# A change to a kernel

A Trainium2 kernel in raw Bass. Each change is traced through the code before it is run; then its result is given, and at the end why.

## The inputs

From the reference program:

~~~python
D_MODEL = 1024
BATCH = 1
SEQ = 512
DEPTH = 2
HEAD_DIM = 64
ROPE_DIMS = HEAD_DIM // 4
ROPE_THETA = 500000.0
Q_BLOCK = 128
CONV_W = 3
CONV_WIDTH = 512
DIFF_HEADS = 4
DIFF_V_DIM = 2 * HEAD_DIM
NSA_HEADS = 8
NSA_GROUPS = 2
NSA_HPG = NSA_HEADS // NSA_GROUPS
CMP_BLOCK = 32
CMP_STRIDE = 16
SEL_BLOCK = 64
SEL_TOPK = 16
N_LOCAL_SEL = 2
WINDOW = 512
PHI_HIDDEN = 128
BRANCH_WIDTH = 512
N_BRANCHES = 3
D_FF = 2816
ALPHA = (2 * DEPTH) ** 0.25
BETA = (8 * DEPTH) ** -0.25
LN_EPS = 1e-5
NEG = -1e30
BIG = 1e30
COL_SIZES = (CONV_WIDTH, CONV_WIDTH, CONV_WIDTH,
             DIFF_HEADS * 2 * HEAD_DIM, DIFF_HEADS * 2 * HEAD_DIM, DIFF_HEADS * DIFF_V_DIM,
             NSA_HEADS * HEAD_DIM, 6 * NSA_GROUPS * HEAD_DIM, N_BRANCHES * NSA_HEADS,
             N_BRANCHES * D_MODEL)
D_IN = sum(COL_SIZES)
SPLIT_POINTS = tuple(int(c) for c in np.cumsum(COL_SIZES)[:-1])
GRID_W = 64
CTX_LEN = 256
EPS = 1e-6
NEG_2 = -1e30
FOURIER_WIDTH = D_MODEL // 2
NA_KH = 8
def setup_inputs(seed=0):
    out = dict(first_inputs(seed))
    for name, value in second_inputs(seed + 1).items():
        if name != "x":
            out[name + "_2"] = value
    return out
def setup_inputs(seed=0):
    import zlib
    import numpy as np
    out = dict(_drawn_inputs(seed))
    spreads = {}
    factors = {'diff_lambda': 6.265,
     'diff_subln': 8.0,
     'nsa_cmp_pos': 7.435,
     'ffn_conv_b': 5.475,
     'ada_b_2': 2.976,
     'norm1_g_2': 8.0,
     'norm2_g_2': 6.324,
     'ev_q_norm_2': 8.0,
     'ev_k_norm_2': 8.0,
     'ev_sink_2': 8.0,
     'od_q_norm_2': 8.0,
     'od_k_norm_2': 8.0,
     'od_rel_bias_2': 25.041}
    for name, (base, spread) in spreads.items():
        noise = np.random.default_rng([zlib.crc32(name.encode()), seed]).standard_normal(out[name].shape)
        drawn = base * np.exp(spread * noise) if base else spread * noise
        out[name] = __import__('jax').numpy.asarray(drawn.astype(out[name].dtype))
    for name, factor in factors.items():
        out[name] = (out[name] * factor).astype(out[name].dtype)
    return out
~~~

## The kernel

This version passes the check below. Parts that the changes do not touch are left out, as marked.

~~~python
import math
from contextlib import ExitStack
import numpy as np
import concourse.bass as bass
from concourse import mybir
F32 = mybir.dt.float32
F32R = mybir.dt.float32r
ALU = mybir.AluOpType
ACT = mybir.ActivationFunctionType
AX = mybir.AxisListType
P = 128
D = 1024
S = 512
# ... lines 14 to 18 left out
PW = 2048
# ... lines 20 to 24 left out
NCMP = 31
LAM_INIT = [0.8 - 0.6 * math.exp(-0.3 * l) for l in range(DEPTH)]
def panel_plan():
# ... lines 28 to 32 left out
    def add(tag, width, fn):
        plan.append((tag, width, fn))
    ada = [(l, q) for l in range(DEPTH) for q in range(48)]
    def add_ada(n=1):
        for _ in range(n):
# ... lines 38 to 43 left out
    for l in range(DEPTH):
        for part, c0 in (("dq", 1536), ("dk", 2048), ("dv", 2560)):
# ... lines 46 to 72 left out
        for br in range(3):
            for mp in range(4):
# ... lines 75 to 79 left out
                c0 = 4376 + br * D + mp * 256
# ... lines 81 to 158 left out
    after = np.where(p[None, :] <= p[:, None], f(0), f(NEG)).astype(f)
# ... lines 160 to 184 left out
def grid_columns():
# ... lines 186 to 188 left out
    for i in (0, 1, 3):
        kc = np.concatenate([tiles[i], tiles[(i + 1) % 4]])
        out.append((p % 8, 16 * i + p // 8, np.tile(rows, 32), np.repeat(kc, 8)))
    return out
def grid_bias(rel):
    out = []
    for qr, qc, kr, kc in grid_columns():
        c0 = np.clip(qc - 8, 0, 48)[:, None]
# ... lines 197 to 199 left out
    return np.concatenate(out, axis=2)
# ... lines 201 to 243 left out
        self.free = []
class Ring:
    def __init__(self, banks):
        self.banks = banks
        self.n = 0
    def next(self):
        b = self.banks[self.n % len(self.banks)]
        self.n += 1
        return b
# ... lines 253 to 260 left out
        self.after = {}
# ... lines 262 to 273 left out
M0 = 17800
def build(nc, wts, cst1, cst2, big, par, crow, lamb, xin, xT, ctxT, relb, out):
# ... lines 276 to 282 left out
    with ctx:
        def sem(name):
            return ctx.enter_context(nc.semaphore(name))
        def buf(name, shape, off, dt=F32):
            n = int(np.prod(shape[1:]))
            assert off + n <= 53200 and off % 8 == 0, (name, off, n)
            return nc.alloc_sbuf_tensor_at(name, shape, dt, offset=BASE + 4 * off).ap()
        ps = ctx.enter_context(nc.psum_tensor("ps", [P, 8, 512], F32))
        banks = [Bank(ps[:, b, :]) for b in range(8)]
        lanes = {e: Lane(sem("done_" + e)) for e in ("pe", "act", "dve", "pool")}
        order = []
        def add(kind, **fields):
            u = Rec(fields, kind=kind, id=len(order))
            order.append(u)
            return u
        def PE(u):
            return "pe", u.id
# ... lines 300 to 312 left out
        NRAW, NLT, NHL = 2, 2, 2
        RAW = [buf(f"raw{i}", [P, PW], i * PW) for i in range(NRAW)]
        LT = [buf(f"lt{i}", [P, 1024], 2 * PW + i * 1024) for i in range(NLT)]
# ... lines 316 to 346 left out
        hook = {"gen": None, "rate": 12}
        def later(queue, wait, fn):
            queue.append((tick[0] + wait, fn))
# ... lines 350 to 366 left out
        def step():
            tick[0] += 1
            run_later(turns, 1)
            run_later(lows, 1)
            run_later(small, 4)
            run_later(light, 1)
            if tick[0] * hook["rate"] // 12 > (tick[0] - 1) * hook["rate"] // 12:
                bg()
# ... lines 375 to 380 left out
        for n, (tag, w, _) in enumerate(plan):
# ... lines 382 to 422 left out
        def get(tag, k):
            while plan[st["at"]][0][0] == "ada" and tag[0] != "ada":
                _, l_, q_ = plan[st["at"]][0]
# ... lines 426 to 429 left out
            kind, r, _ = place[n]
# ... lines 431 to 456 left out
        def dense(out_, sh, sl, mh, ml, first, last, end, x, weights=None, free=()):
            return PE(add("dense", out=out_, sh=sh, sl=sl, mh=mh, ml=ml, first=first, last=last, end=end,
                          weights=weights, x=list(x), free=list(free)))
        def split(src, h, l, came, free=()):
            return DVE(add("split", src=src, h=h, l=l, came=list(came), free=[t for t in free if t]))
        def evac(dst, src, came, func=None, scale=1.0, bias=0.0, free=()):
            return ACT_(add("evac", dst=dst, src=src, func=func or ACT.Copy, scale=scale, bias=bias, came=list(came), free=list(free)))
# ... lines 464 to 505 left out
        def fence(*extra, stores=True):
            w = now() + ([stored[0]] if stored[0] and stores else []) + list(extra)
            add("fence", all=w)
            return w
# ... lines 510 to 518 left out
        XX = buf("xx", [P, 8, S], M0 + 8192)
        XC = buf("xc", [P, 8, C], M0 + 12288)
# ... lines 521 to 531 left out
        x_ks = [split(X0[:, k, :], XHb[:, k, :], XLb[:, k, :], [(s_xk[k // 2], 16)]) for k in range(8)]
        x_ready = x_ks[7]
        mod_ready = [None, None]
        GR, AT = Ring(banks[0:3]), Ring(banks[5:7])
        FR = Ring(banks[0:7])
# ... lines 537 to 541 left out
        cb_t = evac(CB[:, :, :], CB[:, :, :], [(s_cb, 16)], ACT.Silu)
# ... lines 543 to 554 left out
        def mix(l):
# ... lines 556 to 565 left out
            NQ = buf(f"nq{l}", [P, 4, S], z0 + 6144)
# ... lines 567 to 572 left out
            PB = buf(f"pb{l}", [P, 2048], z0 + 10504)
            PTB = [buf(f"ptb{l}{i}", [P, 1024], z0 + 12552 + 1024 * i) for i in range(2)]
# ... lines 575 to 580 left out
            fw = fence(stores=False)
# ... lines 582 to 584 left out
            LB = PB[:, 0:256]
# ... lines 586 to 588 left out
            def rope(b, dst, key, then=None, scale=1.0):
                run_later(turns, force=True)
                a = evac(tmp, b.ap, [b.w], scale=scale, free=tmp_free[0])
                b.free = [a]
                def turn():
                    b2 = GR.next()
# ... lines 595 to 600 left out
            def rope_chunks(tag, dst):
                for h in range(2):
                    p = get(((tag, h), l), 8)
                    for m, r in enumerate(both_chunks(p, 8, XH, XL, TOK, GR, x_ks, (tag, h) == ("dq", 0))):
                        rope(r[0], dst[:, 2 * h + m, :], tag, scale=SCALE if tag in ("dq", "nq") else 1.0)
            def tm_tile(p, i, width, ring=GR):
                b = ring.next()
                for k in range(8):
# ... lines 609 to 611 left out
                    step()
# ... lines 613 to 615 left out
            for h in range(2):
                p = get((("dv", h), l), 8)
                for i in range(4):
                    b, t = tm_tile(p, i, 256)
                    dv_t = evac(DV[:, i, h * 256:h * 256 + 256], b.ap[:, 0:256], [t])
# ... lines 621 to 623 left out
            a = evac(LAM[:, 2:4], LAM[:, 0:2], [DVE(u)], ACT.Exp)
# ... lines 625 to 630 left out
            def kp_add(w_, src, came):
                b = GR.next()
# ... lines 633 to 635 left out
            def phi_panel(w_, half):
                b = banks[7]
                p = get((("phi", w_, half), l), 8)
                for j in range(8):
                    jj = half * 8 + j
                    def one_(j=j, jj=jj):
                        u = add("phi", out=b.ap[:, 0:2 * NCMP], w=p.v[:, j, :], x=KP[w_][:, jj, :, :].rearrange("p g n -> p (g n)"),
                                first=jj == 0, last=jj == 15, weights=p.w, kp=kp_t[w_], free=b.free if jj == 0 else [], end=j == 7)
                        if j == 7:
                            p.done(PE(u))
                            if half == 1:
                                second_layer(w_, b, PE(u))
                    later(small, 2 if half == 0 else 0, one_)
            def second_layer(w_, b, t):
                a = evac(HG[:, w_ * 64:w_ * 64 + 2 * NCMP], b.ap[:, 0:2 * NCMP], [t], ACT.Gelu)
                h_ = [HG[:, w_ * 64 + g * NCMP:w_ * 64 + g * NCMP + NCMP] for g in range(2)]
                if w_ == 0:
                    u = add("phi2", parts=[(b.ap[g * 64:g * 64 + 64, 0:NCMP], Q(("w2k", l)), h_[g]) for g in range(2)], came=a)
                    cc_t[0] = evac(KCP[:, 0:NCMP], b.ap[:, 0:NCMP], [PE(u)])
                else:
                    u = add("phi2", parts=[(b.ap[0:NCMP, 64 * g:64 * g + 64], h_[g], Q(("w2v", l))) for g in range(2)], came=a)
                    cc_t[0] = evac(VCP[0:NCMP, :], b.ap[0:NCMP, 0:P], [PE(u)])
                b.free = [cc_t[0]]
            y_t = {}
            OBK = banks[7]
            SA = banks[3:5]
            SA[0].free = SA[0].free + SA[1].free
            ptf, of = [[], []], [[]]
            turn_no, strip, held = [0], [0, PB, PBY[0], PBY[1]], []
            ng_t = [None]
            vs_t = [None]
            def room(n):
                a, ends = strip[0], [0]
                for t in strip[1:]:
                    ends.append(ends[-1] + t.shape[1])
# ... lines 671 to 673 left out
                j = max(j for j, e in enumerate(ends) if e <= a)
# ... lines 675 to 679 left out
                held.append(e)
                return e, [x.free for x in over]
            def turned(src, n, came):
# ... lines 683 to 685 left out
                for k0 in range(0, n, 4):
                    k1 = min(n, k0 + 4)
                    b = AT.next()
                    t = turn_blocks(b, [src[:, k * P:k * P + P] for k in range(k0, k1)], [came])
                    b.free = [evac(PTB[j][:, k0 * P:k1 * P], b.ap[:, 0:(k1 - k0) * P], [t], free=free)]
# ... lines 691 to 704 left out
            def diff_item(h, i):
# ... lines 706 to 713 left out
                def s3():
                    if i == 0:
                        run_later(turns, force=True)
                    j, b = z["j"], AT.next()
                    rs = stat()
                    u = add("diff_out", b=b.ap[:, 0:P], p=PTB[j], v=DV[:, :, h * P:h * P + P], n=i + 1, came=z["t"], v_t=dv_t,
                            free=b.free, o=OB[:, i, :], o_free=of[0], ss=stat(), rr=stat(), rs=rs)
                    ptf[j] = [PE(u)]
# ... lines 722 to 725 left out
                    if i == 3:
                        def turn():
                            b2 = AT.next()
                            t = turn_blocks(b2, [OB[:, k, :] for k in range(4)], [z["o"]])
                            of[0] = [t]
                            y_t["b"] = evac(YB[:, h, :], b2.ap, [t], scale=Q(("sub", l)))
# ... lines 732 to 734 left out
            def cmp_item(c):
                z = {}
                def s1():
                    z["e"], w = room(256)
                    p = z["p"] = z["e"].ap[:, 0:8 * NCMP]
                    u = add("cmp_scores", s=ps[:, 3:5, 0:4 * NCMP], p=p, p_free=w, max=stat(8), came=[rt["nq"], cc_t[0]], free=SA[0].free,
                            parts=[(SA[g].ap[:, i * NCMP:i * NCMP + NCMP], NQ[g * 64:g * 64 + 64, c, i * P:i * P + P],
# ... lines 742 to 747 left out
                def s2():
# ... lines 749 to 751 left out
                    for g in range(2):
                        b = AT.next()
                        u = add("cmp_turn", b=b.ap, p=z["p"][:, g * 4 * NCMP:g * 4 * NCMP + 4 * NCMP], came=z["w"], free=b.free,
                                pt=PTB[j][0:NCMP, g * S:g * S + S], pt_free=free)
                        z["e"]["free"] = PE(u)
                        b.free = [ACT_(u)]
                        z["t"] += b.free
                def s3():
                    j = z["j"]
                    u = add("cmp_out", came=z["t"] + [cc_t[0]], free=OBK.free, parts=[
                        (OBK.ap[g * 64:g * 64 + 64, :], VCP[0:NCMP, g * 64:g * 64 + 64], PTB[j][0:NCMP, g * S:g * S + S]) for g in range(2)])
                    ptf[j] = [PE(u)]
                return s1, weigh, s2, s3
            def nsa_item(c, i, src):
# ... lines 766 to 775 left out
                def s3():
                    j = z["j"]
                    u = add("gated_out", out=[OBK.ap[g * 64:g * 64 + 64, i * P:i * P + P] for g in range(2)], n=i + 1, last=last,
                            v=[[VS[:, k, src, g * 64:g * 64 + 64] for k in range(i + 1)] for g in range(2)],
                            p=[PTB[j][:, g * n:g * n + n] for g in range(2)], came=z["t"], vs=vs_t[0])
                    ptf[j] = [PE(u)]
                    if last:
                        y_t["c"] = evac(YC[:, c, :], OBK.ap, [PE(u)])
                        OBK.free = [y_t["c"]]
                return s1, weigh, s2, s3
            def pipeline(items):
                n = len(items)
                for t in range(n + 4):
                    for stages in (((0, 0), (1, 1)), ((3, 4),), ((2, 3),)):
                        for stage, lag in stages:
                            if 0 <= t - lag < n:
                                items[t - lag][stage]()
# ... lines 793 to 803 left out
            hook["gen"], hook["rate"] = diff_part(), 5
# ... lines 805 to 810 left out
            vc_t = evac(VC, r[0].ap, [t])
# ... lines 812 to 823 left out
            for i in range(4):
                b, t = tm_tile(p, i, 256)
                vs_t[0] = evac(VS[:, i, :, :].rearrange("p s n -> p (s n)"), b.ap[:, 0:256], [t])
# ... lines 827 to 830 left out
            for i in range(4):
                b, t = tm_tile(p, i, 24)
                b.free = [evac(NG[:, i, :], b.ap[:, 0:24], [t])]
            p.done(t)
            ng_t[0] = evac(NG[:, :, :], NG[:, :, :], b.free, ACT.Sigmoid)
            y_ks, diff_end = [], []
            ab_free, gs_free = [kp_t, kp_t], [tmp_free[0], tmp_free[0]]
            for cp in range(2):
                p = get((("ab", cp), l), 8)
                for m in range(2):
                    r, t = fm_chunk(p, m, 8, XH, XL, TOK, GR, xw)
                    ab_t = evac(MG[:, m, :], r[0].ap, [r[0].w], free=ab_free[m])
# ... lines 843 to 846 left out
                for c in (2 * cp, 2 * cp + 1):
                    p = get((("acv", c), l), 8)
                    r, t = fm_chunk(p, 0, 8, XH, XL, TOK, GR, xw)
                    a = evac(GS[0], r[0].ap, [r[0].w], free=gs_free[0])
# ... lines 851 to 860 left out
                    y_ks.append(split(GG, YH[:, c, :], YL[:, c, :], [DVE(u2)], [stored[0], *diff_end]))
                    if c == 0:
# ... lines 863 to 867 left out
                        strip[:] = [0, PB, PBV]
                        hook["gen"], hook["rate"] = nsa_part(), 6
# ... lines 870 to 872 left out
            def branch(br, y_ks, mw=None):
                for mp in range(4):
                    pg, s_ = get((("mg", br, mp), l), 8), []
                    for m in range(2):
                        r, t = fm_chunk(pg, m, 8, XH, XL, TOK, GR, xw)
                        s_.append(evac(GS[m], r[0].ap, [t], ACT.Sigmoid, free=gs_free[m]))
# ... lines 879 to 881 left out
                    for m in range(2):
# ... lines 883 to 886 left out
                        if br == 2:
                            m_ks.append(split(mo, MH[:, 2 * mp + m, :], ML[:, 2 * mp + m, :], [DVE(u)], [mw]))
# ... lines 889 to 892 left out
            for br, Y, key in ((1, YB, "b"), (2, YC, "c")):
# ... lines 894 to 896 left out
                y_ks = [split(Y[:, c, :], YH[:, c, :], YL[:, c, :], [y_t[key]], [yt]) for c in range(4)]
# ... lines 898 to 908 left out
        def layer_norm(l, which, tag, act_of, a_ks, xres, pieces, xkeep, piece_done=None):
# ... lines 910 to 915 left out
            for half in range(2):
                bs = banks[half * 4:half * 4 + 4]
                for q, (k0, k1) in enumerate(pieces):
                    p = get(((tag, half, q), l), k1 - k0)
                    for i in range(4):
                        for k in range(k0, k1):
                            h_, l_ = act_of(k, i)
                            t = dense(bs[i].ap, h_, l_, p.h[:, k - k0, :], p.l[:, k - k0, :], k == 0, k == pieces[-1][1] - 1,
                                      k == k1 - 1, [a_ks[k]], p.w if k == k0 else None, bs[i].free if (q, k) == (0, k0) else ())
                            step()
# ... lines 926 to 939 left out
            for k0 in (0, 4):
                for i in range(4):
                    for k in range(k0, k0 + 4):
                        turned_t[k] = PE(add("ln_turn", out=banks[k].ap[:, i * P:i * P + P], x=XT[:, i, k * P:k * P + P], eye=ident,
                                             came=z_t[i], less=int(k0 == 0), free=banks[k].free + [tab] if i == 0 else [], end=i == 3))
            def parts(k):
                b = banks[k]
                return dict(b=b.ap, bias=gb[:, 8 + k:9 + k], scale=gb[:, k:k + 1], came=turned_t[k])
            tt_free = [[], [], []]
            def shift(k):
                j = 1 + k // 2 % 2
                u = add("ln_shift", t=TZ[j], t_free=tt_free[j], **parts(k))
                banks[k].free = [DVE(u)]
            def halves(k):
                if k % 2:
                    j = 1 + k // 2 % 2
                    u = add("ln_halves", t=TZ[j], h=XH[:, k, :], l=XL[:, k, :], came=banks[k].free[0])
                else:
                    j = 0
                    u = add("ln_split", t=TZ[0], t_free=tt_free[0], h=XH[:, k, :], l=XL[:, k, :], **parts(k))
                    banks[k].free = [ACT_(u)]
                x_ks[k] = DVE(u)
                tt_free[j] = [DVE(u)]
            if last2:
                for k in range(8):
                    u = add("ln_last", x=XX[:, k, :], **parts(k))
                    x_ks[k] = ACT_(u)
                    banks[k].free = [ACT_(u)]
# ... lines 968 to 989 left out
        def ffn1(l):
# ... lines 991 to 993 left out
            w = fence(stores=False)
# ... lines 995 to 999 left out
            for j in range(NF):
                p = get((("up", j), l), 8)
                for m, r in enumerate(both_chunks(p, 8, XHa, XLa, TOK, FR, x_ks, j == 0)):
# ... lines 1003 to 1007 left out
                g_ks.append(split(HA[:, j % 2, 0, :], GH[:, j, :], GL[:, j, :], [DVE(u)], [stored[0] if j >= 14 else None]))
# ... lines 1009 to 1014 left out
        HH = buf("hh", [P, 8, 768], M0 + 14336, F32R)
        HL = buf("hl", [P, 8, 768], M0 + 20480, F32R)
        SA = buf("sa", [P, 768], M0 + 32768)
        SQ = [buf("sq0", [P, 768], M0 + 34336), buf("sq1", [P, 768], M0 + 33536)]
        TT = [buf("tt0", [P, 768], M0 + 33536), buf("tt1", [P, 768], M0 + 34336)]
        GM = buf("gm", [P, 8, 2], M0 + 34304)
        BOTH = [(0, S), (S, 768)]
# ... lines 1022 to 1036 left out
        def root(j, b):
            a, e = span[j]
            n_ = (e - a) // P
            return mean_root(j, b, PE(add("token_sums", out=b.ap, srcs=[SA[:, a:e], SQ[1][:, a:e]], nb=n_, came=[sa_t[j], sq_t[j]], free=b.free)))
# ... lines 1041 to 1055 left out
        def early_sums(k, came):
            q, b = SQ[k % 2][:, 0:S], banks[0]
            s_ = DVE(add("squares_dve", x=XX[:, k, :], q=q, came=came, free=sq_free[0][k % 2]))
            u = add("early_sums", out=b.ap, src=q, came=s_, free=b.free if k == 0 else [], zero=ST[:, 253:254].to_broadcast([P, 4]), first=k == 0)
            sq_free[0][k % 2] = [PE(u)]
            if k == 7:
                early["rs"] = mean_root(0, b, PE(u))
                early["rs_ctx"] = root(1, banks[1])
        early.update(tables=early_tables, piece=early_piece, sums=early_sums)
        def second():
            nonlocal tab
            tab, bigw = (s_ct2, 16), (s_big, 16)
            add("load", dst=BT[:, :], src=big, sem=s_big, free=now("pe", "act", "dve"))
            FR = Ring(banks[0:6])
            xr_t = [x_ready]
            rs_t = [early["rs"], early["rs_ctx"]]
            def by_row(t, c0=0, c1=64):
                return t.rearrange("p (r c) -> p c r", r=8)[:, c0:c1, :]
            def by_column(t):
                return t.rearrange("p (c r) -> p c r", r=8)
            def norm(l, which, both, grid=False):
# ... lines 1077 to 1081 left out
                def scaled(j, k, rb):
                    t, r, b = TT[k % 2], banks[6 + j].ap, n[j][1] - n[j][0]
                    parts = [(t[:, n[j][0]:n[j][1]], (XX, XC)[j][:, k, :], GM[:, k, j:j + 1], r[:, 0:b])]
                    if grid and j == 0:
                        parts = [(by_column(t[:, n0:n1]), by_row(XX[:, k, :], c0, c1), GM[:, k, 0:1], by_row(r, c0, c1))
                                 for n0, n1, c0, c1 in ((0, 64, 56, 64), (64, S, 0, 56))]
                    td[k % 2] = DVE(add("norm_scale", came=[rb, gm], parts=parts))
                    banks[6 + j].free = [td[k % 2]]
                def rows(j, k0, k1, rb):
                    a, b = n[j]
                    for k in range(k0, k1):
                        if k == 0:
                            scaled(j, 0, rb)
                        u = ACT_(add("norm_hi", came=td[k % 2], h=HH[:, k, a:b], t=TT[k % 2][:, a:b], shift=MOD[:, l, sh + k, j:j + 1]))
                        if k < 7:
                            scaled(j, k + 1, rb)
                        hs[j].append(DVE(add("norm_lo", came=u, h=HH[:, k, a:b], l=HL[:, k, a:b], t=TT[k % 2][:, a:b],
# ... lines 1099 to 1104 left out
                def spread(j, d):
                    a, b = n[j]
                    sa_free[j] = [PE(add("spread", out=banks[6 + j].ap[:, 0:b - a], ones=K2("ones"), d=SA[:, a:b], came=d, free=banks[6 + j].free))]
                    return sa_free[j][0]
                if rs_t[0] is None:
                    rs_t[0] = root(0, banks[6])
# ... lines 1111 to 1113 left out
                if both:
                    if rs_t[1] is None:
                        rs_t[1] = root(1, banks[7])
# ... lines 1117 to 1135 left out
            def project(p, ms, nk, xh, xl, per_k, l, which, both, sums, grid=False):
                def part(m, j):
                    (b,), t = fm_chunk(p, m, nk, xh, xl, [BOTH[j]], FR, [], per_k)
# ... lines 1139 to 1143 left out
                for m, j in todo:
                    if both and sums and (ms[m], j) == (7, 1):
                        rs_t[0] = root(0, banks[6])
                    t = part(m, j)
                p.done(t)
            def ffn2(l, ns):
# ... lines 1150 to 1156 left out
                for part, (j0, j1) in enumerate(PARTS):
                    prev = now("pe")[0]
                    g_ks = []
                    for j in range(j0, j1):
                        p = get((("gu", j), l), 8)
                        halves = both_chunks(p, 8, HH, HL, ns, FR, h_ks, j == 0)
                        tg = TG[j % 2]
                        for b, (n0, n1) in zip(next(halves), ns):
                            b.free = [evac(tg[:, n0:n1], b.ap[:, 0:n1 - n0], [b.w], ACT.Silu, free=[tg_free[j % 2]])]
                            a = b.free[0]
                        for b, (n0, n1) in zip(next(halves), ns):
                            u = add("up_times", t=tg[:, n0:n1], b=b.ap[:, 0:n1 - n0], came=[a, b.w])
                            b.free = [DVE(u)]
                        assert next(halves, None) is None
                        g_ks.append(split(tg[:, 0:e], GH[:, j - j0, 0:e], GL[:, j - j0, 0:e], [DVE(u)], [prev]))
# ... lines 1172 to 1181 left out
            class Heads:
# ... lines 1183 to 1186 left out
                def push(self, b, t, tile, nh, g_row, rope, place_, query):
# ... lines 1188 to 1190 left out
                    self.row.append(x)
# ... lines 1192 to 1195 left out
                def end(self):
                    self.scale(self.row[-1])
                    while self.row:
                        self.turn(self.row.pop(0))
# ... lines 1200 to 1215 left out
                def turn(self, x):
                    u, b2 = U[x.n % 3], FR.next()
# ... lines 1218 to 1220 left out
            def tm_bank(p, i, h_ks, width=256):
                b = FR.next()
                b.free_too = []
                for k in range(8):
                    t = dense(b.ap[:, 0:width], HH[:, k, i * P:i * P + P], HL[:, k, i * P:i * P + P],
                              p.h[:, k, 0:width], p.l[:, k, 0:width], k == 0, k == 7, k == 7, [h_ks[i >= 4][k]],
                              *((p.w, b.free) if k == 0 else ()))
                return b, t
            def tm_first(p, h_ks, width=256):
                bs = [FR.next() for _ in range(4)]
                for k in range(8):
                    for i, b in enumerate(bs):
                        b.w = dense(b.ap[:, 0:width], HH[:, k, i * P:i * P + P], HL[:, k, i * P:i * P + P],
                                    p.h[:, k, 0:width], p.l[:, k, 0:width], k == 0, k == 7, k == 7, [h_ks[0][k]],
                                    *((p.w, b.free) if k == 0 else ()))
                        step()
# ... lines 1237 to 1243 stand in the diff
                def pair(n, it):
                    z = {}
                    w, nk = it["w"], it["w"] // P
                    j, jt = n % len(PB), n % len(PTB)
                    def s1():
                        b, c1 = SR2.next(), max(w, 512)
                        parts = [[(b.ap[:, g * c1 + o_:g * c1 + o_ + k[g].shape[-1]], it["q"][g], k[g]) for o_, k in it["k"]] for g in range(2)]
                        if w == 640:
                            a, e = parts
                            groups = [[a[0], e[3], a[1], e[4], *a[2:]], e[:3]]
                        else:
                            groups = [[x for two in zip(*parts) for x in two]]
                        z["r"], z["es"] = stat(2), stat(2)
                        u = add("pair_scores", p=[PB[j][:, g * w:g * w + w] for g in range(2)], s=[b.ap[:, g * c1:g * c1 + w] for g in range(2)], groups=groups,
                                plus=it["plus"](), least=it["least"], nb=stat(2), sum=z["r"], es=z["es"], sink=it["sink"],
                                came=it["came"], plus_t=it["plus_t"], free=b.free, p_free=pbf[j])
# ... lines 1260 to 1262 left out
                    def norm_():
                        u = add("pair_weights", r=z["r"], es=z["es"] if it["sink"] else None, zz=stat(2), inv=stat(2),
                                p=[PB[j][:, g * w:g * w + w] for g in range(2)], came=z["a"])
                        z["e"] = DVE(u)
                    def s2():
                        z["t"] = []
                        free = ptf[jt]
                        for k0 in range(0, 2 * nk, 4):
                            k1 = min(k0 + 4, 2 * nk)
                            b = AT2.next()
                            t = turn_blocks(b, [PB[j][:, k * P:k * P + P] for k in range(k0, k1)], [z["e"]])
                            dst, src = PTB[jt][:, k0 * P:k1 * P], b.ap[:, 0:(k1 - k0) * P]
                            if k0 == 8 or (nk, k0, n % 4) == (4, 4, 3):
                                a = DVE(add("evac_dve", dst=dst, src=src, came=t, free=free))
                            else:
                                a = evac(dst, src, [t], free=free)
                            b.free = [a]
                            z["t"].append(a)
                        pbf[j] = [t]
                    def s3():
                        b, c0 = it["bank"], it["col"]
                        u = add("pair_out", out=[b.ap[g * 64:g * 64 + 64, c0:c0 + P] for g in range(2)], v=it["v"],
                                p=[PTB[jt][:, g * w:g * w + w] for g in range(2)], n=nk, came=z["t"] + it["v_t"], free=b.free if it["first"] else [])
                        ptf[jt] = [PE(u)]
                        z["o"] = PE(u)
                    def s4():
                        if it["last"]:
                            it["bank"].free = [it["finish"](it["bank"], z["o"])]
# ... lines 1291 to 1300 stand in the diff
                b.free = sum((banks[a].free for a in members), [])
                return b
            nothing = lambda *_: None
            def even():
                h_ks = norm(0, 1, True)
                FT = buf("ft", [P, 4, 768], M0)
                QT = buf("eqt", [P, 4, 768], M0 + 3072)
# ... lines 1308 to 1314 stand in the diff
                    p = get((("ef", q), 0), 8)
                    for m, r in enumerate(both_chunks(p, 8, HH, HL, BOTH, FR, h_ks, q == 0)):
                        for b, (n0, n1) in zip(r, BOTH):
                            f_t = evac(FT[:, 2 * q + m, n0:n1], b.ap[:, 0:n1 - n0], [b.w])
                            b.free = [f_t]
                hd, last_t = Heads(), {}
                for q in range(3):
                    p = get((("eqkv", q), 0), 8)
                    for i in range(6):
                        b, t = tm_bank(p, i, h_ks)
                        if i == 5:
                            p.done(t)
                        if q == 2:
                            v_t = evac(VT[:, i, :], b.ap[:, 128:256], [t])
                            b.free_too = [v_t]
                        def place_(b2, t2, q=q, i=i):
                            if q < 2:
                                last_t["q"] = evac(QT[:, 2 * q:2 * q + 2, i * P:i * P + P],
                                                   b2.ap[:, 0:256].rearrange("p (a n) -> p a n", a=2), [t2])
                            else:
# ... lines 1335 to 1348 stand in the diff
                    for i in range(6):
                        halves = [slice(g * 64, g * 64 + 64) for g in range(2)]
                        if i < 4:
                            blocks = {0: [1, 0, 4, 5], 3: [3, 4, 5, 2]}.get(i, [i - 1, i + 1, i, 4, 5])
                            w0 = {0: 4, 3: 0}.get(i, 3) * P
                        else:
                            blocks, w0 = [4, 5], 0
                        w = len(blocks) * P
                        def finish(b, t, c=c, n0=0 if i < 4 else 512, n=512 if i < 4 else 256):
                            o_ks[n0 > 0][c] = split(b.ap[:, 0:n], OH[:, c, n0:n0 + n], OL[:, c, n0:n0 + n], [t], [ft_read[c]])
                            assert ft_read[c]
                            return o_ks[n0 > 0][c]
                        pairs.append(dict(
                            w=w, q=[QT[pp, c, i * P:i * P + P] for pp in halves],
                            k=[(y * P, [KT[pp, j * P:j * P + P] for pp in halves]) for y, j in enumerate(blocks)],
                            plus=lambda w0=w0, w=w: [win[:, w0:w0 + w]] * 2, plus_t=[tab], scored=nothing,
                            least=[NS[:, h:h + 1] for h in (c, c + 4)], sink=[Q("sink")[:, h:h + 1] for h in (c, c + 4)],
# ... lines 1366 to 1396 stand in the diff
                    for m in range(4):
                        for j in range(2):
                            (b,), t = fm_chunk(p, m, 4, HH, HL, [BOTH[j]], DR, [], f_ks)
                            residual(b, 4 * q + m, j, 0, 1, False)
                    p.done(t)
                finish_bg()
                for b in banks[0:3]:
                    b.free = now("dve")
                for q in range(2):
                    p = get((("eo", 1, q), 0), 4)
                    project(p, range(4 * q, 4 * q + 4), 4, OH, OL, o_ks, 0, 1, True, True)
            def odd():
                h_ks = norm(1, 1, True, True)
                QT = buf("oqt", [P, 8, S], M0)
                KT = buf("okt", [P, 8, 768], M0 + 26624)
                VX = buf("ovx", [P, 4, D], M0 + 4096)
                VC = buf("ovc", [P, 2, D], M0 + 12288)
                hd, last_t = Heads(), {}
                for q in range(12):
# ... lines 1416 to 1419 left out
                    for i in range(n):
# ... lines 1421 to 1423 left out
                        if q >= 8:
                            if hd.row:
                                hd.end()
                            dst = (VX[:, i, :] if i < 4 else VC[:, i - 4, :])[:, (q - 8) * 256:(q - 8) * 256 + 256]
                            v_t = evac(dst, b.ap[:, 0:256], [t])
                            b.free = [v_t]
                            continue
                        def place_(b2, t2, i=i, q=q):
# ... lines 1432 to 1438 left out
                            for T_, c0, n0, a0, a1, gain in at_:
                                last_t["q"] = evac(T_[:, c0:c0 + 2, n0:n0 + a1 - a0], src[:, :, a0:a1], [t2], scale=gain)
                            return last_t["q"]
                        hd.push(b, t, i, 4, None, False, place_, q < 4)
                w = fence()
# ... lines 1444 to 1446 left out
                PB = [buf(f"opb{i}", [P, 1024], M0 + 22528 + 1024 * i) for i in range(4)]
                PTB = [buf(f"opt{i}", [P, 1024], M0 + 32768 + 1024 * i) for i in range(2)]
# ... lines 1449 to 1456 left out
                o_ks, pairs = [None] * 8, []
                for c in range(8):
                    for i in range(4):
# ... lines 1460 to 1471 left out
                        def finish(b, t, c=c):
                            o_ks[c] = split(b.ap, OH[:, c, :], OL[:, c, :], [t])
                            return o_ks[c]
                        pairs.append(dict(
# ... lines 1476 to 1479 left out
                            v_t=[v_t], bank=banks[6 + c % 2], col=i * P, first=i == 0, last=i == 3, finish=finish))
                for _ in attend(pairs, PB, PTB, [score_set((0, 1)), score_set((2, 3))], banks[4:6]):
                    pass
                for b in banks[0:4]:
                    b.free = now("dve")
                fence()
                for q in range(4):
# ... lines 1487 to 1490 left out
                    for m, (b,) in enumerate(both_chunks(p, 8, OH, OL, TOK, FR, o_ks, True)):
                        residual(b, m, 0, 1, 1, grid=True)
            even()
            ffn2(0, BOTH)
# ... lines 1495 to 1502 left out
        def pe_program(T, pe):
            def matmul(*a, **kw):
                return T.matmul(*a, skip_group_check=True, **kw)
            for u in order:
                kind = u.kind
                if kind == "dense":
# ... lines 1509 to 1517 left out
                    if u.end:
                        i.then_inc(*pe.inc())
                elif kind == "turn_blocks":
                    for t in u.came + u.free:
                        pe.wait_ge(*at(t))
                    for j, s in enumerate(u.srcs):
# ... lines 1524 to 1540 left out
                elif kind == "phi":
# ... lines 1542 to 1546 left out
                    if u.end:
                        i.then_inc(*pe.inc())
                elif kind == "phi2":
                    pe.wait_ge(*prm)
                    pe.wait_ge(*at(u.came))
                    for o_, s, m in u.parts:
# ... lines 1553 to 1563 left out
                elif kind == "cmp_scores":
                    for t in u.came + u.free:
                        pe.wait_ge(*at(t))
                    for o_, q, k in u.parts:
# ... lines 1568 to 1576 left out
                elif kind == "cmp_out":
                    for t in u.came + u.free:
                        pe.wait_ge(*at(t))
                    for o_, v, p in u.parts:
# ... lines 1581 to 1590 left out
                elif kind == "ln_turn":
# ... lines 1592 to 1595 left out
                    if u.end:
                        i.then_inc(*pe.inc())
                elif kind == "token_sums":
                    for t in u.came + u.free:
                        pe.wait_ge(*at(t))
                    for j in range(u.nb):
                        for y, s in enumerate(u.srcs):
# ... lines 1603 to 1619 left out
                elif kind == "dft_channels":
# ... lines 1621 to 1623 left out
                elif kind == "dft_tokens":
# ... lines 1625 to 1627 left out
                    for a, f, first, last in u.parts:
                        i = matmul(u.out, a, f, start=first, stop=last)
                    i.then_inc(*pe.inc())
                elif kind == "pair_scores":
                    for t in u.came + u.free:
                        pe.wait_ge(*at(t))
                    for n, group in enumerate(u.groups):
# ... lines 1635 to 1647 left out
        def act_program(A, act):
            for u in order:
# ... lines 1650 to 1655 left out
                elif kind == "split":
# ... lines 1657 to 1660 left out
                elif kind == "evac":
# ... lines 1662 to 1669 left out
                elif kind == "fence":
# ... lines 1671 to 1674 left out
                elif kind == "diff_out":
                    act.wait_ge(*at(PE(u)))
# ... lines 1677 to 1686 left out
                elif kind == "cmp_turn":
                    act.wait_ge(*at(PE(u)))
# ... lines 1689 to 1758 left out
        def dve_program(V, dve):
# ... lines 1760 to 1777 left out
            for u in order:
# ... lines 1779 to 1785 left out
                elif kind == "split":
# ... lines 1787 to 1790 left out
                elif kind == "fence":
# ... lines 1792 to 1801 left out
                elif kind == "rope":
# ... lines 1803 to 1805 left out
                    dve.wait_ge(*at(PE(u)))
# ... lines 1807 to 1816 left out
                elif kind == "block_pos":
                    dve.wait_ge(*at(u.came))
                    dve.wait_ge(*prm)
                    dve.wait_ge(*at(PE(u)))
# ... lines 1821 to 1838 left out
                elif kind == "cmp_scores":
                    dve.wait_ge(*at(PE(u)))
# ... lines 1841 to 1932 left out
                elif kind == "norm_scale":
                    for t in u.came:
                        dve.wait_ge(*at(t))
                    for o_, x, g, r in u.parts:
# ... lines 1937 to 1974 left out
                elif kind == "pair_scores":
                    dve.wait_ge(*at(PE(u)))
# ... lines 1977 to 1999 left out
        def pool_program(G, pool):
# ... lines 2001 to 2008 left out
            for u in order:
# ... lines 2010 to 2016 left out
                elif kind == "fence":
# ... lines 2018 to 2061 left out
        def _(eng):
# ... lines 2063 to 2066 left out
        def _(eng):
# ... lines 2068 to 2070 left out
        def _(eng):
# ... lines 2072 to 2074 left out
        def _(eng):
# ... lines 2076 to 2078 left out
        def _(eng):
            lanes["pool"].begin(eng)
            pool_program(nc.gpsimd, lanes["pool"])
def host_arrays(i):
# ... lines 2083 to 2085 left out
    for tag, w, fn in panel_plan():
        a = fn(i)
        assert a.shape == (P, w), (tag, a.shape, w)
        panels.append(c(a).reshape(-1))
    rb = grid_bias(i["od_rel_bias_2"][0])
    return dict(
        wts=np.concatenate(panels), cst1=c(np.concatenate([v for _, v in one], axis=1)),
        cst2=c(np.concatenate([v for _, v in two], axis=1)), big=c(np.concatenate([v for _, v in big], axis=1)),
# ... lines 2094 to 2106 left out
~~~

## The check

Each version is built for the chip and then run in the instruction-level simulator with its race detector on. The run must end, and the outputs must be finite and agree with the reference within bounds. A version can fail by a data race, a semaphore race, a deadlock, NaN or inf, wrong values, a read of memory that it has not written, or a refusal by the build. The simulator fills memory that was never written with NaN and refuses most reads of bytes that still belong to an earlier tile. The race detector takes semaphore waits and drains, with what follows from them, as order. Queue order serves between TensorE's matmuls and transposes, except in the row-tile case below; on another engine it does not order a compute instruction's write after an earlier compute instruction's read, whatever the distance. It also counts as data races, when nothing orders them, two engines on one PSUM bank and 32-partition quadrant, reads included; two matmuls from different row tiles of one tiling mode into one bank and quadrant; and two Pool instructions in which different Q7 cores both read or both write the same 16 partitions, the cores being counted from each operand's start partition. A wait on an engine's compute instruction covers its earlier compute instructions. Most reads of SBUF or PSUM bytes last written under another tensor's name are refused, padding included.

## Change 1, to the kernel above

~~~diff
--- before.py
+++ after.py
@@ -1237,7 +1237,7 @@
                 for b in bs:
                     b.free_too = []
                 return bs
-            def attend(pairs, PB, PTB, sets, turn_banks):
+            def attend(pairs, PB, PTB, sets, turn_banks, stages=((0, 0), (1, 1), (4, 5), (2, 3), (3, 4))):
                 SR2, AT2 = Ring(sets), Ring(turn_banks)
                 n_ = now()
                 pbf, ptf = [list(n_) for _ in PB], [list(n_) for _ in PTB]
@@ -1291,10 +1291,10 @@
                     return s1, norm_, s2, s3, s4
                 made = [pair(n, it) for n, it in enumerate(pairs)]
                 for x_ in range(len(made) + 5):
-                    for stage, lag in ((0, 0), (1, 1), (4, 5), (2, 3), (3, 4)):
+                    for stage, lag in stages:
                         if 0 <= x_ - lag < len(made):
                             made[x_ - lag][stage]()
-                            if stage in (1, 2, 3):
+                            if stage < 4:
                                 yield
             def score_set(members):
                 b = Bank(ps[:, members[0]:members[-1] + 1, :].rearrange("p a n -> p (a n)"))
@@ -1308,7 +1308,8 @@
                 KT = buf("ekt", [P, 768], M0 + 6144)
                 VT = buf("evt", [P, 6, P], M0 + 32000)
                 NS = RS[:, 0, 0:8]
-                AF = [buf(f"af{i}", [P, 256], M0 + (34048 + 256 * i if i < 4 else 19968 + 256 * (i - 4)))[:, :] for i in range(6)]
+                AF = [[buf(f"af{i}", [P, 512], M0 + (34048, 34560, 19968)[i])[:, :] for i in range(3)],
+                      [LT[0][:, 0:512], LT[0][:, 512:1024], LT[1][:, 0:512]]]
                 OH, OL = buf("eoh", [P, 4, 768], M0 + 3072, F32R), buf("eol", [P, 4, 768], M0, F32R)
                 ns_t = DVE(add("minus_sink", ns=NS, sink=Q("sink")))
                 for q in range(2):
@@ -1335,14 +1336,40 @@
                                 last_t["q"] = evac(KT[:, i * P:i * P + P], b2.ap[:, 0:P], [t2])
                             return last_t["q"]
                         hd.push(b, t, i, 4 if q < 2 else 2, Q("evq") if q < 2 else Q("evk"), i < 4, place_, q < 2)
-                hd.end()
-                fence()
                 def B(name):
                     a, w_ = boff[name]
                     return BT[:, a:a + w_]
+                DR, af, a_ks, f_ks, ft_read = Ring(banks[6:8]), [[[]] * 3, [[]] * 3], [[None] * 3, [None] * 3], ([], []), [None] * 4
+                def channels(g):
+                    y = 1 - g % 2
+                    for z in range(3):
+                        b = DR.next()
+                        for i in (2 * z, 2 * z + 1):
+                            t = PE(add("dft_channels", out=b.ap[:, i % 2 * 256:i % 2 * 256 + 256], x=FT[:, g, i * P:i * P + P], f=B("fcs"),
+                                       came=[f_t, bigw], free=b.free))
+                            step()
+                        a_ks[y][z] = evac(AF[y][z], b.ap, [t], free=af[y][z])
+                        b.free = [a_ks[y][z]]
+                    ft_read[g] = t
+                def tokens(g):
+                    y = 1 - g % 2
+                    for j, (name, n, i0) in enumerate((("fl", 4, 0), ("fc", 2, 4))):
+                        b, (n0, n1) = DR.next(), BOTH[j]
+                        f = B(name).rearrange("p (s i n) -> p s i n", s=2, i=n)
+                        for i in range(n):
+                            z, c0 = (i0 + i) // 2, i % 2 * 256
+                            t = PE(add("dft_tokens", out=b.ap[:, 0:n1 - n0], came=a_ks[y][z], free=b.free if i == 0 else [], parts=[
+                                (AF[y][z][:, c0 + s * P:c0 + s * P + P], f[:, s, i, :], (s, i) == (0, 0), (s, i) == (1, n - 1)) for s in range(2)]))
+                            af[y][z] = [t]
+                            for _ in range(3 - j):
+                                step()
+                        f_ks[j].append(split(b.ap[:, 0:n1 - n0], HH[:, g, n0:n1], HL[:, g, n0:n1], [t]))
+                        b.free = [f_ks[j][g]]
+                channels(0)
+                hd.end()
+                fence()
                 PB = [buf(f"epb{i}", [P, 1280], M0 + at_) for i, at_ in enumerate((17408, 18688, 23552, 24832))]
                 PTB = [buf(f"ept{i}", [P, 1280], M0 + (6912, 32768)[i]) for i in range(2)]
-                ft_read = [None] * 4
                 o_ks, pairs = ([None] * 4, [None] * 4), []
                 win = K2("win")
                 for c in range(4):
@@ -1366,31 +1393,12 @@
                             came=[last_t["q"]], v=[[VT[:, j, g * 64:g * 64 + 64] for j in blocks] for g in range(2)],
                             v_t=[v_t], bank=banks[5], col=(i if i < 4 else i - 4) * P, first=i in (0, 4),
                             last=i in (3, 5), finish=finish))
-                hook["gen"] = attend(pairs, PB, PTB, [score_set((0, 1, 2))], banks[3:5])
-                DR, af, f_ks = Ring(banks[6:8]), [[]] * 6, ([], [])
-                hook["rate"] = 5
+                hook["gen"] = attend(pairs, PB, PTB, [score_set((0, 1, 2))], banks[3:5], ((0, 0), (1, 1), (3, 4), (2, 3), (4, 4)))
+                hook["rate"] = 6
                 for g in range(4):
-                    a_ks = []
-                    for i in range(6):
-                        b = DR.next()
-                        t = PE(add("dft_channels", out=b.ap[:, 0:256], x=FT[:, g, i * P:i * P + P], f=B("fcs"), came=[f_t, bigw], free=b.free))
-                        a_ks.append(evac(AF[i], b.ap[:, 0:256], [t], free=af[i]))
-                        b.free = [a_ks[i]]
-                        step()
-                    ft_read[g] = t
-                    for j, (name, n, i0) in enumerate((("fl", 4, 0), ("fc", 2, 4))):
-                        b, (n0, n1) = DR.next(), BOTH[j]
-                        f = B(name).rearrange("p (s i n) -> p s i n", s=2, i=n)
-                        for i in range(n):
-                            t = PE(add("dft_tokens", out=b.ap[:, 0:n1 - n0], came=a_ks[i0 + i], free=b.free if i == 0 else [], parts=[
-                                (AF[i0 + i][:, s * P:s * P + P], f[:, s, i, :], (s, i) == (0, 0), (s, i) == (1, n - 1)) for s in range(2)]))
-                            af[i0 + i] = [t]
-                            step()
-                            step()
-                            if j == 0:
-                                step()
-                        f_ks[j].append(split(b.ap[:, 0:n1 - n0], HH[:, g, n0:n1], HL[:, g, n0:n1], [t]))
-                        b.free = [f_ks[j][g]]
+                    if g < 3:
+                        channels(g + 1)
+                    tokens(g)
                 hook["rate"] = 6
                 for q in range(2):
                     p = get((("eo", 0, q), 0), 4)
~~~

### Trace

1. The diff, hunk by hunk.
   - (a) `attend` gains `stages`, whose default is the old order.
   - (b) The loop uses it, and `stage < 4` now also yields after stage 0.
   - (c) `AF` changes from six 256-wide tiles to two sets of three 512-wide tiles. Set 0 is at M0+34048, M0+34560 and M0+19968. Set 1 is `LT[0]` in two halves and the first half of `LT[1]`.
   - (d) `DR`, `af`, `a_ks`, `f_ks` and `ft_read` move up, on banks 6 and 7. `channels` and `tokens` are new. `channels(0)` runs before `hd.end()` and `fence()`.
   - (e) `attend` in `even` gets stages (0,0),(1,1),(3,4),(2,3),(4,4), rate 6 replaces 5, and the loop runs `channels(g + 1)` then `tokens(g)`.

2. Hunks (a, b). `odd` passes no `stages` and consumes the generator with `pass`, so an extra yield changes nothing there. In `even`, a pair now takes four yields instead of three, at a higher rate. `finish_bg()` stands before `eo 1`, where `o_ks` is used. A shift in pacing therefore leaves no `o_ks` entry unset, as far as the printed lines show.

3. Stage order by hand, for pair n.
   - s1 is at trip n, norm_ at n+1, s2 at n+3, s3 at n+4, and s4 at n+4 after s3.
   - Trip 0: only s1(0). Trip 3: s1(3), norm_(2), s2(0). Trip 4: s1(4), norm_(3), s3(0), s2(1), s4(0).
   - The last trip is `len(made)+4`: 24 pairs give x_ = 28, with lag 4 selecting pair 24, which is out of range. Pair 23 ends at trip 27, so nothing is cut off.
   - `z["t"]` comes from s2 one trip before s3. `z["o"]` is set by s3 immediately before s4. All keys exist.

4. Can a slot be reused too early?
   - `PB` has 4 slots. s1(4) at trip 4 uses `p_free=pbf[0]`, and `pbf[0] = [t]` was set by s2(0) at trip 3.
   - `PTB` has 2 slots. s2(2) at trip 5 takes `free = ptf[0]`, set by s3(0) at trip 4.
   - A middle case: s2(13) at trip 16 needs s3(11), which is at trip 15.
   - In each case the Python list is updated before it is read, and it holds the true last reader.

5. Bank 5.
   - Pair 3 has `last`, so s4(3) at trip 7 sets `it["bank"].free`. Pair 4 has `first`, and s3(4) at trip 8 takes `b.free`.
   - The same holds for pairs 5 and 6: s4(5) at trip 9, s3(6) at trip 10.
   - `finish` now directly follows its own `pair_out`, but waits on `[t]`, which is that `pair_out`. No read of an unfinished sum arises.

6. Does an earlier finish hit `QT` or `FT`?
   - `OH` (M0+3072) lies over `QT`, and `OL` (M0) over `FT`.
   - At finish for c=0, i=3, columns 0 to 511 of chunk 0 are written. The scores of pairs 4 and 5 read that chunk in columns 512 to 767, so they are disjoint.
   - Scores of pairs 0 to 3 precede `pair_out(3)` on PE, and the wait on it covers them.
   - For `FT`, the split waits `ft_read[c]`. `channels(0)` sets it before the generator exists. `ft_read[1]` needs six steps, far fewer than the dozens of yields before pair 9 finishes.
   - Each g costs 6 + 12 + 4 = 22 steps, or 11 turns at rate 6. `ft_read[2]` is set by step 28 and `ft_read[3]` by step 50, still well before pairs 15 and 21 finish. The `assert ft_read[c]` holds if `bg()` makes one turn, a line that is left out.

7. `AF` indices.
   - In `channels`, z = 0, 1, 2 takes i = (0,1), (2,3), (4,5), with columns 0 and 256 of one bank: 512 fp32 = 2 KiB, exactly a bank.
   - In `tokens`, j=0 has i = 0..3, z = 0,0,1,1 and c0 = 0,256,0,256. j=1 has i0 = 4, z = 2,2 and c0 = 0,256. Token block i0+i thus finds its own 256 columns, and s selects 128 within them. Values agree with the old `AF[i0 + i]`.

8. Two matmul groups in one bank: does the second damage the first?
   - The PSUM page of the Trainium skill says a starting matmul clears bits over the bank, not data, so trouble needs an open accumulation.
   - Each `dft_channels` reads one `x` of 128 partitions and one `f`, a complete product. The body at lines 1621 to 1623 is left out, but previously every block in its own bank was complete in one unit.
   - The first half's data stays. The evacuation waits on the second `t`, so ACT reads only after both.

9. Double buffering.
   - `channels(0)` fills set 1 and `channels(1)` set 0; `tokens(0)` reads set 1. `channels(2)` overwrites set 1 with `free=af[1][z]`, the last token matmuls of g=0. `channels(3)` waits for those of g=1.
   - `af[y][z] = [t]` is overwritten by the odd i, the later PE instruction, which covers the even one.
   - The nested `[[]] * 3` lists are only assigned by element, never mutated, so the aliasing is harmless.

10. Banks 6 and 7.
   - Per g there are five `DR.next()` calls, so the parity alternates. Still, each `Bank` carries its own `free`: the ACT evacuation, or the DVE half of the split.
   - On entry they hold `banks[6 + j].free = [td[k % 2]]` from `norm`, its last DVE read. The heads work uses `FR`, banks 0 to 5, and attention uses 0 to 5, so there is no shared bank.

11. `channels(0)` ahead of the fence.
   - It reads `FT`, waiting on `f_t`, the last FT evacuation on ACT, which covers the earlier ones, and `BT` through `bigw`. `B` is defined just above it.
   - It writes only `LT` and banks 6 and 7. Set 0 and the `HH`/`HL` writes first occur in `channels(1)` and `tokens(0)`, after `fence()`.
   - Set 0 covers M0+34048..35072 and M0+19968..20480, exactly the old ranges. The upper end is 17800+35072 = 52872, below 53200. `PB` ends at 19968 on one side and starts at 23552 on the other. `HH[:, 0:4]` ends at 17408. All are clear.

12. Who else owns `LT`?
   - It is `buf(f"lt{i}", [P, 1024], …)`, an F32 ring beside `RAW`. 1024 is the width of an 8×128 unsplit panel, as `phi` reads in `p.v[:, j, :]`, and there is a queue named `light`.
   - Could an earlier panel reader still be active? The ACT write waits on `t`, a PE instruction later than every earlier PE read, and the wait covers those; DVE readers of earlier light panels are covered because PE, before `t`, waited for `h_ks`, DVE instructions issued after them. A load that such a reader consumed is complete too.
   - Could a later panel load land there? The panels visibly requested after this point in `even` are `eo` and `gu`, which use `p.h`/`p.l` or `fm_chunk`. The placement lines 382 to 456 and the `add_ada` lines are left out, so a remaining `ada` panel in this span is not excluded by print.
   - The names match: writes and reads both go through `LT`, so no foreign-name read occurs.

13. Weighing. Slots, banks, indices and the overlaps with `QT` and `FT` close on printed lines. The riskiest new access is the evacuation into `AF[1]`, that is `LT`. Its write is ordered after old readers by `[t]`, and its reads by `came=a_ks[y][z]`. What remains is an unseen panel load into `LT`, which would be a data race. No printed line shows one, so the forecast is a pass.

Verdict before the run: it passes the check (chance of passing: 77 in 100).

### Result

The version passed the check.

## Why change 1 passed

A near version failed with a data race:

~~~text
RaceCondition: Single-core race (core 0)
WRITE(af1_163) without proper synchronization with prior op READ(uq1_157) which is DVE instruction #2696, but this WRITE is only synchronized with DVE instructions through #2695.
Prior Instruction I-30954 : DVE TensorReduce wait:S[done_dve]>=2119 out=[dt.float32@st_61_set+232:[[256, 128], [1, 2]]] in=[dt.float32@uq1_157_set:[[256, 128], [64, 2], [1, 64]]] op=AluOpType.add axis=AxisListType.X  update:S[done_dve]++1
Current Instruction I-23419 : ACT Activation wait:S[done_act]>=1117 out=[dt.float32@af1_163_set:[[512, 128], [1, 512]]] in=[dt.float32@ps_set+3584:[[4096, 128], [1, 512]], 0, 1, 0] func=ActivationFunctionType.Copy  update:S[done_act]++1
~~~

From that version to this one:

~~~diff
--- before.py
+++ after.py
@@ -1342,5 +1342,5 @@
                 DR, af, a_ks, f_ks, ft_read = Ring(banks[6:8]), [[[]] * 3, [[]] * 3], [[None] * 3, [None] * 3], ([], []), [None] * 4
                 def channels(g):
-                    y = g % 2
+                    y = 1 - g % 2
                     for z in range(3):
                         b = DR.next()
@@ -1353,5 +1353,5 @@
                     ft_read[g] = t
                 def tokens(g):
-                    y = g % 2
+                    y = 1 - g % 2
                     for j, (name, n, i0) in enumerate((("fl", 4, 0), ("fc", 2, 4))):
                         b, (n0, n1) = DR.next(), BOTH[j]
~~~

The dangerous spot is `channels(0)`, now placed before `hd.end()` and `fence()`, while the `Heads` work is unfinished. `y = 1 - g % 2` gives y = 1 at g = 0, so its three evacuations go to `LT[0]` and `LT[1]`. Set 0, at M0+34048, M0+34560 and M0+19968, is first written by `channels(1)`, after the fence.

The near version had `y = g % 2`, so g = 0 took set 0. Its message names the pair: the ACT write of `af1_163`, 512 wide, from `ps_set+3584`, against the DVE TensorReduce reading `uq1_157`. 3584/512 is bank 7, and `DR` gives banks 6, 7, 6, so this is z = 1. The call is likely `channels(0)`, since the other set-0 call in that version, `channels(2)`, follows the fence. `uq1` is likely a `Heads` scratch tile: the reduce covers two 64-wide heads, as in the pushes with `q` equal to 2. Its allocation is left out.

The write was ordered with DVE through #2695 only, and the reader is #2696. The deciding rule, from the check and this message, is that a write by another engine needs a wait covering the earlier reader; `[t]` covers the matmuls, not that reduce. In the kernel before the change, every `AF` write followed `fence()`.

The trace in hindsight. The forecast was right. Step 11 decided it: `channels(0)` writes only `LT` and banks 6 and 7, and set 0 waits until after `fence()`. It did not say who holds set 0's bytes before the fence; the message supplies `uq1`. No step that the forecast rested on is proved false, but three details are wrong. Step 3 says that s3 sets `z["o"]` immediately before s4, and step 5 that `finish` directly follows its own `pair_out`; the order (3,4),(2,3),(4,4) puts s2 of the next pair between them, as step 3's own list for trip 4 shows. Step 12 counts `gu` among the panels requested in `even`, but the print requests it in `ffn2`, after `even`. Step 6 rested on the left-out `bg()`, step 8 on the left-out `dft_channels` body, and step 12 on the left-out panel placement. The pass settles the doubt of step 12 for this build: no load into `LT` raced. It also shows that the `assert ft_read[c]` held and that two products in one bank gave right values in the simulator. A chip run is not run.

To carry over. When work is moved ahead of a fence and its buffers alternate between two sets, work out which set the first call takes, and check that this set's bytes are free of tiles still in use before the fence.
